# A change to a kernel

A Trainium2 kernel in Tile. Each change is traced through the code before it is run; then its result is given, and at the end why.

## The inputs

From the reference program:

~~~python
D_MODEL = 1024
BATCH = 1
SEQ = 1024
DEPTH = 2
DEC_BATCH = 1
DEC_SEQ = 1024
PAST_LEN = 128
GRID_W = 64
HEAD_DIM = 64
N_MIXERS = 4
GROUP_W = D_MODEL // N_MIXERS
N_HEADS_G = GROUP_W // HEAD_DIM
N_KV = 2
REP = N_HEADS_G // N_KV
KV_W = N_KV * HEAD_DIM
D_MIX = N_MIXERS * GROUP_W
RWKV_DECAY_RANK = 64
RWKV_A_RANK = 64
RWKV_SHIFT_W = 3 * GROUP_W + RWKV_DECAY_RANK + RWKV_A_RANK
LRU_C = 8.0
LRU_BLOCKS = 4
LRU_BLK = GROUP_W // LRU_BLOCKS
CONV_W = 4
CONV_LEFT = 2
Q_BLOCK = 128
WINDOW = 128
ROPE_THETA = 10000.0
NORM_EPS = 1e-6
GN_EPS = 64e-5
NEG = -1e30
A_W = RWKV_SHIFT_W + GROUP_W
B_W = GROUP_W + 2 * KV_W + GROUP_W
C_W = 2 * GROUP_W
D_W = GROUP_W + 2 * KV_W + GROUP_W
D_IN = A_W + B_W + C_W + D_W
kernel_name = "hybrid_bidir_parallel_heads_encoder"
_drawn_inputs = setup_inputs
def setup_inputs(seed: int = 0) -> dict:
    key = jax.random.key(seed)
    ks = jax.random.split(key, 24)
    L, G = DEPTH, GROUP_W
    nrm = lambda k, s: jax.random.normal(k, s, jnp.float32)
    a_target = jax.random.uniform(ks[20], (L, 2, G), jnp.float32, 0.9, 0.999)
    a_base = a_target ** (1.0 / LRU_C)
    lam = jnp.log(a_base) - jnp.log1p(-a_base)
    return {
        "x_prompt": nrm(ks[0], (BATCH, SEQ, D_MODEL)),
        "x_sample": nrm(ks[1], (DEC_BATCH, DEC_SEQ, D_MODEL)),
        "norm_g": 1.0 + 0.02 * nrm(ks[2], (L, D_MODEL)),
        "w_in": nrm(ks[3], (L, D_MODEL, D_IN)) * D_MODEL ** -0.5,
        "w_out": nrm(ks[4], (L, D_MIX, D_MODEL)) * D_MIX ** -0.5,
        "rwkv_shift": jax.random.uniform(ks[5], (L, 2, RWKV_SHIFT_W), jnp.float32, 0.0, 0.5),
        "rwkv_w0": jax.random.uniform(ks[6], (L, 2, G), jnp.float32, -6.0, 1.0),
        "rwkv_w_up": 0.1 * nrm(ks[7], (L, 2, RWKV_DECAY_RANK, G)),
        "rwkv_a0": 0.5 * nrm(ks[8], (L, 2, G)),
        "rwkv_a_up": 0.5 * RWKV_A_RANK ** -0.5 * nrm(ks[9], (L, 2, RWKV_A_RANK, G)),
        "rwkv_k_k": 0.85 + 0.02 * nrm(ks[10], (L, G)),
        "rwkv_k_a": 1.0 + 0.02 * nrm(ks[11], (L, G)),
        "rwkv_r_k": 0.1 * nrm(ks[12], (L, N_HEADS_G, HEAD_DIM)),
        "rwkv_ln_g": 1.0 + 0.02 * nrm(ks[13], (L, G)),
        "rwkv_ln_b": 0.02 * nrm(ks[14], (L, G)),
        "attn_q_norm": 1.0 + 0.02 * nrm(ks[15], (L, HEAD_DIM)),
        "attn_k_norm": 1.0 + 0.02 * nrm(ks[16], (L, HEAD_DIM)),
        "lru_conv_w": CONV_W ** -0.5 * nrm(ks[17], (L, CONV_W, G)),
        "lru_conv_b": 0.02 * nrm(ks[18], (L, G)),
        "lru_gate_w": LRU_BLK ** -0.5 * nrm(ks[19], (L, 2, 2, LRU_BLOCKS, LRU_BLK, LRU_BLK)),
        "lru_gate_b": 0.02 * nrm(ks[21], (L, 2, 2, G)),
        "lru_lambda": lam,
        "swa_sink": nrm(ks[22], (L, N_HEADS_G)),
        "final_g": 1.0 + 0.02 * nrm(ks[23], (D_MODEL,)),
    }
def setup_inputs(seed=0):
    import zlib
    import numpy as np
    out = dict(_drawn_inputs(seed))
    spreads = {}
    factors = {'rwkv_w_up': 3.346,
     'rwkv_k_k': 6.481,
     'rwkv_k_a': 5.482,
     'rwkv_ln_g': 7.083,
     'rwkv_ln_b': 6.307,
     'attn_q_norm': 8.0,
     'attn_k_norm': 8.0,
     'lru_gate_b': 26.206,
     'swa_sink': 6.403,
     'final_g': 8.435}
    for name, (base, spread) in spreads.items():
        noise = np.random.default_rng([zlib.crc32(name.encode()), seed]).standard_normal(out[name].shape)
        drawn = base * np.exp(spread * noise) if base else spread * noise
        out[name] = __import__('jax').numpy.asarray(drawn.astype(out[name].dtype))
    for name, factor in factors.items():
        out[name] = (out[name] * factor).astype(out[name].dtype)
    return out
~~~

## The kernel

This version passes the check below. Parts that the changes do not touch are left out, as marked.

~~~python
import math
from contextlib import ExitStack
import concourse.bass as bass
import concourse.tile as tile
from concourse import mybir
from concourse._compat import with_exitstack
F32 = mybir.dt.float32
F32R = mybir.dt.float32r
I32 = mybir.dt.int32
AF = mybir.ActivationFunctionType
ALU = mybir.AluOpType
AX = mybir.AxisListType
PSUM = bass.MemoryType.PSUM
DRAM = bass.MemoryType.DRAM
T = 1024
D = 1024
DEPTH = 2
ND = D // 128
NT = T // 128
CH = 64
NCH = T // CH
HT = T // 2
HC = NCH // 2
A_OFF, B_OFF, C_OFF, D_OFF = 0, 1152, 1920, 2432
ZA, ZB, ZD, ZC, ZN = 0, 7, 11, 15, 17
SC = -0.5 * math.exp(-0.5)
KEXP = 0.5 * CH * math.exp(-0.5)
LN2 = math.log(2.0)
R_NORM, R_SH0, R_SH1, R_W0, R_A0, R_KK, R_KA, R_RK = 0, 8, 15, 22, 26, 30, 32, 34
R_LNG, R_LNB, R_CW, R_CB, R_GB, R_LAM, R_ALL = 36, 38, 40, 48, 50, 58, 62
X_C0, X_HW0, X_HA0, X_KA2, X_RK, X_HGB, X_LA, X_NLA, X_ALL = 0, 7, 11, 15, 17, 19, 27, 31, 35
BUFS = {"halo": 2, "tp": 7, "ar": 4, "y": 2, "e": 7, "h": 16, "oh": 16}
class Trunk:
    def __init__(self, ctx, tc, w):
        self.tc, self.nc, self.w = tc, tc.nc, w
        pool = lambda name, bufs, **kw: ctx.enter_context(tc.tile_pool(name=name, bufs=bufs, **kw))
        self.const = pool("const", 1)
        self.par = pool("par", 2)
        self.smp = pool("small", 2)
        self.wp = pool("w", 2)
        self.pjp = pool("pj", 2, space=PSUM)
        self.pxp = pool("px", 3, space=PSUM)
        self.pap = pool("pa", 3, space=PSUM)
        self.drp = pool("dr", 1, space=DRAM)
        self.n = 0
    def nm(self, s):
        self.n += 1
        return f"{s}_{self.n}"
    def t(self, pool, tag, shape=(128, HT), dt=F32, **kw):
        if tag in BUFS:
            kw["bufs"] = BUFS[tag]
        return pool.tile(list(shape), dt, tag=tag, name=self.nm(tag), **kw)
    def small(self, s, shape, dt=F32):
        return self.t(self.smp, s, shape, dt)
    def px(self, shape=(128, 512)):
        return self.t(self.pxp, "px", shape)
    def pa(self, shape=(128, 512)):
        return self.t(self.pap, "pa", shape)
    def pj(self, shape=(128, 512)):
        return self.t(self.pjp, "pj", shape)
    def load(self, out, src):
        self.nc.sync.dma_start(out=out, in_=src)
    def mm(self, out, lhsT, rhs, start=True, stop=True, skip=False):
        if skip:
            self.nc.tensor.matmul(out=out, lhsT=lhsT, rhs=rhs, start=start, stop=stop, skip_group_check=True)
        else:
            self.nc.tensor.matmul(out=out, lhsT=lhsT, rhs=rhs, start=start, stop=stop)
    def load_consts(self):
        nc, w, c = self.nc, self.w, self.const
        self.ident = c.tile([128, 128], F32, name="ident")
        self.load(self.ident, w["c_ident"])
        self.identr = c.tile([128, 128], F32R, name="identr")
        nc.vector.tensor_copy(out=self.identr, in_=self.ident)
        self.ident2 = c.tile([128, CH], F32, name="ident2")
        self.load(self.ident2[0:64], w["c_ident"][0:64, 0:64])
        self.load(self.ident2[64:128], w["c_ident"][0:64, 0:64])
        self.bb = c.tile([128, 128], F32, name="bb")
        self.load(self.bb, w["c_bb"])
        self.bones = c.tile([128, 2], F32, name="bones")
        self.load(self.bones, w["c_bones"])
        self.ones = c.tile([128, 64], F32, name="ones")
        nc.vector.memset(self.ones, 1.0)
        self.onesr = c.tile([128, 128], F32R, name="onesr")
        nc.vector.tensor_copy(out=self.onesr, in_=self.ones[:, 0:1].to_broadcast([128, 128]))
        self.gmask = c.tile([128, 2, 2, CH], F32, name="gmask")
        self.load(self.gmask, w["c_gmask"])
        self.rst = [c.tile([128, NT], F32, name=f"rst{s}") for s in range(2)]
        self.smask = c.tile([128, HT], F32, name="smask")
        nc.vector.memset(self.smask, 1.0)
        nc.vector.memset(self.smask.rearrange("p (c t) -> p c t", t=CH)[:, :, 0:1], 0.0)
        self.cb = c.tile([128, 4], F32, name="cb")
# ... lines 92 to 94 left out
    def load_layer(self, l):
        nc, w = self.nc, self.w
        L = {"l": l}
        rows = self.t(self.par, "rows", (R_ALL, 128))
        def put(r, src):
            self.load(rows[r:r + src.shape[0], :], src)
        v1 = lambda a: a.rearrange("(k p) -> k p", p=128)
# ... lines 102 to 116 left out
        pt = self.px((128, R_ALL))
# ... lines 118 to 139 left out
        v.reciprocal(out=sp[:, 3], in_=sp[:, 3])
# ... lines 141 to 158 left out
        return L
    def rsqrt(self, x, shape, tag):
        v = self.nc.vector
        y = self.small(tag + "y", shape)
        t = self.small(tag + "t", shape)
        v.tensor_scalar(out=t.bitcast(I32), in0=x.bitcast(I32), scalar1=1, scalar2=None, op0=ALU.logical_shift_right)
        v.tensor_scalar(out=y.bitcast(I32), in0=t.bitcast(I32), scalar1=-1, scalar2=0x5F3759DF, op0=ALU.mult,
                        op1=ALU.add)
        for _ in range(3):
            v.scalar_tensor_tensor(out=t, in0=y, scalar=-0.5, in1=y, op0=ALU.mult, op1=ALU.mult)
            v.tensor_tensor(out=t, in0=t, in1=x, op=ALU.mult)
            v.scalar_tensor_tensor(out=y, in0=t, scalar=1.5, in1=y, op0=ALU.add, op1=ALU.mult)
        return y
    def rms_stat(self, acc, st):
        nc = self.nc
        pst = self.px((128, NT))
        for i in range(NT):
            self.mm(pst[:, i:i + 1], acc[:, 128 * i:128 * i + 128], self.ones[:, 0:1])
        ms = self.small("ms", (128, NT))
        nc.vector.tensor_scalar(out=ms, in0=pst, scalar1=1.0 / D, scalar2=1e-6, op0=ALU.mult, op1=ALU.add)
        r = self.rsqrt(ms, (128, NT), "rms")
        nc.vector.tensor_copy(out=st, in_=r)
    def add_sq(self, pool, acc, x, first):
        nc = self.nc
        if first:
            nc.scalar.activation(out=acc, in_=x, func=AF.Square)
        else:
            sq = self.t(pool, "sq")
            nc.scalar.activation(out=sq, in_=x, func=AF.Square)
            nc.gpsimd.tensor_tensor(out=acc, in0=sq, in1=acc, op=ALU.add)
    def split(self, src, hi, lo):
        self.nc.scalar.copy(out=hi, in_=src)
        self.nc.vector.tensor_tensor(out=lo, in0=src, in1=hi.bitcast(F32), op=ALU.subtract)
    def load_x_first(self, x, xdram, st):
        nc = self.nc
        with self.tc.tile_pool(name=self.nm("xf"), bufs=2) as pool:
# ... lines 195 to 216 left out
        for half in range(2):
# ... lines 218 to 236 left out
    def proj(self, wsrc, c0, h, cb):
        nc = self.nc
        ps = [self.pj() for _ in range(2)]
# ... lines 240 to 253 left out
        for half in range(2):
            cb(half, ps[half])
    def proj_store(self, pool, wsrc, c0, h, dst):
        def cb(half, p):
            m = self.t(pool, "m2")
            self.nc.scalar.copy(out=m, in_=p)
            self.load(dst[:, HT * half:HT * half + HT], m)
        self.proj(wsrc, c0, h, cb)
    def proj_gate(self, pool, wsrc, c0, h, dst):
        def cb(half, p):
            m = self.t(pool, "m2")
            self.nc.scalar.activation(out=m, in_=p, func=AF.Tanh, scale=0.5)
            self.nc.vector.scalar_tensor_tensor(out=m, in0=m, scalar=1.0, in1=p, op0=ALU.add, op1=ALU.mult)
            self.load(dst[:, HT * half:HT * half + HT], m)
        self.proj(wsrc, c0, h, cb)
    def a_load(self, pool, zd, blk, hf, L, tag):
# ... lines 270 to 282 left out
        return o
    def tok(self, dst, src):
        p = self.pa((128, HC, CH))
        for j in range(HC):
            for hs in (slice(0, 64), slice(64, 128)):
                self.mm(p[hs, j], src(j)[hs], self.ident[hs, hs])
        self.nc.scalar.copy(out=dst, in_=p)
    def a_stage(self, pool, zd, bd, p, hf, L, S):
        nc, par, x = self.nc, L["par"], L["x"]
        col = lambda t, i: t[:, i:i + 1]
        H = [slice(0, 64), slice(64, 128)]
# ... lines 294 to 300 left out
        sq = self.t(pool, "tp")
# ... lines 302 to 309 left out
        nc.scalar.copy(out=ex, in_=rs.unsqueeze(3).to_broadcast([128, 4, 2, 64]))
# ... lines 311 to 316 left out
        P = {"vt": vt, "k": k, "r": r, "kk": kk}
# ... lines 318 to 331 left out
    def a_prep_dir(self, pool, p, d, k, r, wa, kk, L, P):
# ... lines 333 to 336 left out
        H = [slice(0, 64), slice(64, 128)]
        tp = lambda: self.t(pool, "tp")
        th, tau = tp(), tp()
        for (b0, dst, bias) in ((0, th, X_HW0), (64, tau, X_HA0)):
# ... lines 341 to 357 left out
        ar = self.t(pool, "ar", (128, HC, 3, CH))
# ... lines 359 to 400 left out
    def a_inverse(self, pool, P):
# ... lines 402 to 404 left out
        NL = [P["nl", 0], P["nl", 1]]
# ... lines 406 to 409 left out
        sq = lambda t: t.rearrange("p n t -> p (n t)")[0:64, 0:1024].rearrange("p (s t) -> p s t", t=32)
# ... lines 411 to 413 left out
        nc.scalar.copy(out=m[0:32], in_=n0[0:32])
# ... lines 415 to 432 left out
        B = [(slice(64 * h, 64 * h + 32), slice(64 * h + 32, 64 * h + 64)) for h in range(2)]
        px = self.pa((128, HC, 32))
# ... lines 435 to 440 left out
        po = self.pa((128, HC, 32))
# ... lines 442 to 451 left out
    def a_post(self, pool, P, hf, S):
        nc = self.nc
        H = [slice(0, 64), slice(64, 128)]
        for d in range(2):
# ... lines 456 to 458 left out
            for g in range(2):
                xq = xs[:, 512 * g:512 * g + 512].rearrange("p (n x t) -> p n x t", x=2, t=CH)
                na, kt = P["na", d, g], P["kt", d, g]
                pf = self.pa((128, 4, 2, CH))
                for j in range(4):
                    for hs in H:
                        self.mm(pf[hs, j], nl[hs, 4 * g + j, 0], na[hs, j])
                nc.scalar.copy(out=xq, in_=pf)
                for (i, dst) in ((0, kt), (1, ar[:, 4 * g:4 * g + 4, 1:3])):
                    pw = self.pa((128, 4, 2, CH))
                    for j in range(4):
                        for hs in H:
                            self.mm(pw[hs, j], xq[hs, j, i], nl[hs, 4 * g + j, 1:3])
                    fl = lambda t: t.rearrange("p n x t -> p n (x t)")
                    nc.vector.tensor_tensor(out=fl(dst), in0=fl(dst), in1=fl(pw), op=ALU.subtract)
        vt = P["vt"]
        for d in range(2):
            pz = self.pa((128, HC, CH))
            for c in range(HC):
                for hs in H:
                    self.mm(pz[hs, c], P["kt", d, c // 4][hs, c % 4, 1], vt[hs, c])
            for g in range(2):
                c0 = HC * hf + 4 * g
                if d == 0:
                    nc.scalar.copy(out=S["z"][c0 // 4][:, :, 0], in_=pz[:, 4 * g:4 * g + 4])
                else:
                    nc.scalar.copy(out=S["z"][(12 - c0) // 4][:, ::-1, 1], in_=pz[:, 4 * g:4 * g + 4])
        py = self.pa((128, HC, CH))
        for d in range(2):
            for c in range(HC):
                for hs in H:
                    self.mm(py[hs, c], P["kt", d, c // 4][hs, c % 4, 0], vt[hs, c], start=d == 0 and c == 0,
                            stop=d == 1, skip=True)
        y = self.t(pool, "y", (128, HC, CH))
        nc.scalar.copy(out=y, in_=py)
        S["y", hf] = y
    def a_steps(self, S):
        nc = self.nc
        H = [slice(0, 64), slice(64, 128)]
        z = lambda i: S["z"][i // 4][:, i % 4]
        am = lambda d, c: S["am", d, c // HC][:, c % HC]
        for i in range(1, NCH - 1):
            zp = self.pa((128, 2, CH))
            for d in range(2):
                c = NCH - 1 - i if d else i
                for hs in H:
                    self.mm(zp[hs, d], am(d, c)[hs, 2], z(i - 1)[hs, d])
            nc.vector.tensor_tensor(out=z(i), in0=z(i), in1=zp, op=ALU.add)
        for hf in range(2):
            py = self.pa((128, HC, CH))
            first = True
            for j in range(HC):
                c = HC * hf + j
                for d, i in ((0, c - 1), (1, NCH - 2 - c)):
                    if i >= 0:
                        for hs in H:
                            self.mm(py[hs, j], am(d, c)[hs, 1], z(i)[hs, d], start=first, stop=True, skip=True)
                        first = False
            y = S["y", hf]
            nc.vector.tensor_tensor(out=y, in0=y, in1=py, op=ALU.add)
    def a_out(self, pool, S, p, L, bd, od):
        nc, par = self.nc, L["par"]
        b3 = lambda t: t.unsqueeze(2).to_broadcast([128, HC, CH])
        for hf in range(2):
            y = S["y", hf]
            mu = self.small("mu", (128, HC))
            nc.vector.tensor_reduce(out=mu, in_=y, axis=AX.X, op=ALU.add)
            nc.vector.tensor_scalar(out=mu, in0=mu, scalar1=1.0 / CH, scalar2=None, op0=ALU.mult)
            nc.vector.tensor_tensor(out=y, in0=y, in1=b3(mu), op=ALU.subtract)
            sq = self.t(pool, "tp", (128, HC, CH))
            nc.scalar.activation(out=sq, in_=y, func=AF.Square)
            va = self.small("va", (128, HC))
            nc.vector.tensor_reduce(out=va, in_=sq, axis=AX.X, op=ALU.add)
            nc.vector.tensor_scalar(out=va, in0=va, scalar1=1.0 / CH, scalar2=64e-5, op0=ALU.mult, op1=ALU.add)
            rs = self.rsqrt(va, (128, HC), "gn")
            nc.vector.tensor_tensor(out=y, in0=y, in1=b3(rs), op=ALU.mult)
            pt = self.pa((128, HC, CH))
            for j in range(HC):
                for hs in (slice(0, 64), slice(64, 128)):
                    self.mm(pt[hs, j], y[hs, j], self.ident[hs, hs])
            o = sq.rearrange("p c t -> p (c t)")
            nc.scalar.activation(out=o, in_=pt.rearrange("p c t -> p (c t)"), func=AF.Identity,
                                 scale=par[:, R_LNG + p:R_LNG + p + 1], bias=par[:, R_LNB + p:R_LNB + p + 1])
            yf = y.rearrange("p c t -> p (c t)")
            self.load(yf, bd[hf])
            nc.gpsimd.tensor_tensor(out=o, in0=o, in1=yf, op=ALU.add)
            self.load(od[:, HT * hf:HT * hf + HT], o)
    def mixer_a(self, zd, L, od):
        with self.tc.tile_pool(name=self.nm("a"), bufs=1) as pool:
# ... lines 548 to 550 left out
            L = dict(L, up=up)
            for p in range(2):
                S = {"z": [self.t(pool, f"z{q}", (128, 4, 2, CH)) for q in range(4)]}
                bd = [self.t(self.drp, "bd", (128, HT), bufs=4) for _ in range(2)]
                for hf in range(2):
                    self.a_stage(pool, zd, bd[hf], p, hf, L, S)
                self.a_steps(S)
                self.a_out(pool, S, p, L, bd, od[p])
    def mixer_c(self, zd, L, od):
        nc, par, x = self.nc, L["par"], L["x"]
        col = lambda t, i: t[:, i:i + 1]
        with self.tc.tile_pool(name=self.nm("c"), bufs=1) as pool:
            big = lambda tag, bufs=1: self.t(pool, tag, (128, T), bufs=bufs)
            gw = self.t(pool, "gw", (128, 4, 2, 128))
            nc.gpsimd.memset(gw, 0.0)
            for q in range(2):
                self.load(gw[64 * q:64 * q + 64, :, :, 64 * q:64 * q + 64],
# ... lines 568 to 610 left out
    def rope_table(self, pool, L, i):
        nc = self.nc
        rope = self.t(pool, "b", (128, 2, NT, 64))
        self.load(rope, self.w["c_rope"])
        rt = self.t(pool, "b", (128, 2, NT, 64))
        g = L["gn"][:, i]
        nc.vector.tensor_tensor(out=rt[:, 0], in0=rope[:, 0], in1=g.unsqueeze(1).to_broadcast([128, NT, 64]),
                                op=ALU.mult)
        gs = g.rearrange("p (h two k) -> p h two k", two=2, k=16)
        o = rt[:, 1].rearrange("p n (h two k) -> p n h two k", two=2, k=16)
        r = rope[:, 1].rearrange("p n (h two k) -> p n h two k", two=2, k=16)
        for a in range(2):
            nc.vector.tensor_tensor(out=o[:, :, :, a, :], in0=r[:, :, :, a, :],
                                    in1=gs[:, :, 1 - a, :].unsqueeze(1).to_broadcast([128, NT, 2, 16]), op=ALU.mult)
        return rt
    def head_norm_rope(self, pool, x, nt, nh, t0, rt):
        nc = self.nc
        n = nt * nh
        f = x.rearrange("p n h j -> p (n h) j")
        sq = self.t(pool, "b", (128, n, 64))
        nc.scalar.activation(out=sq, in_=f, func=AF.Square)
        ss = self.small("hss", (128, n))
        nc.vector.tensor_reduce(out=ss, in_=sq, axis=AX.X, op=ALU.add)
        nc.vector.tensor_scalar(out=ss, in0=ss, scalar1=1.0 / 64, scalar2=1e-6, op0=ALU.mult, op1=ALU.add)
        rs = self.rsqrt(ss, (128, n), "hn")
        nc.vector.tensor_tensor(out=f, in0=f, in1=rs.unsqueeze(2).to_broadcast([128, n, 64]), op=ALU.mult)
        t2 = sq.rearrange("p (n h) (b two k) -> p n h b two k", h=nh, two=2, k=16)
        xs = x.rearrange("p n h (b two k) -> p n h b two k", two=2, k=16)
        sn = rt[:, 1, t0:t0 + nt].rearrange("p n (b two k) -> p n b two k", two=2, k=16)
        for hh in range(nh):
            for a in range(2):
                nc.gpsimd.tensor_tensor(out=t2[:, :, hh, :, a, :], in0=xs[:, :, hh, :, 1 - a, :],
                                        in1=sn[:, :, :, a, :], op=ALU.mult)
        nc.vector.tensor_tensor(out=x, in0=x, in1=rt[:, 0, t0:t0 + nt].unsqueeze(2).to_broadcast([128, nt, nh, 64]),
                                op=ALU.mult)
        nc.vector.tensor_tensor(out=f, in0=f, in1=sq, op=ALU.add)
    def to_tokens(self, raws, dst, n, ps):
        nc = self.nc
        w = 128 * len(raws)
        for i0 in range(0, NT, n):
            p = ps()
            for j in range(n):
                for b, raw in enumerate(raws):
                    nc.tensor.transpose(out=p[:, w * j + 128 * b:w * j + 128 * b + 128],
                                        in_=raw[:, 128 * (i0 + j):128 * (i0 + j) + 128], identity=self.ident)
            nc.scalar.copy(out=dst(i0), in_=p[:, 0:w * n])
    def diag(self, out, x):
        n = x.shape[1]
        self.nc.gpsimd.tensor_tensor(out=out, in0=self.ident.unsqueeze(1).to_broadcast([128, n, 128]),
                                     in1=x.unsqueeze(2).to_broadcast([128, n, 128]), op=ALU.mult)
    def put_max(self, pool, mr, qb, ps):
        for r in range(2):
            for half in range(2):
                dg = self.t(pool, "e", (128, 4, 128), F32R)
                self.diag(dg, mr[:, r, 4 * half:4 * half + 4].bitcast(F32))
                p = ps()
                self.mm(p, self.onesr, dg.rearrange("p n q -> p (n q)"))
                self.nc.scalar.mul(out=qb[r][64:65, HT * half:HT * half + HT], in_=p[64:65], mul=-1.0)
    def finish_head_pair(self, pool, po, pd, out):
        nc = self.nc
        rec = self.t(pool, "e")
        nc.vector.reciprocal(out=rec, in_=pd)
        t = self.t(pool, "e")
        nc.vector.tensor_tensor(out=t, in0=rec, in1=po, op=ALU.mult)
        self.load(out, t)
    def mixer_bd(self, zd, L, od):
        with self.tc.tile_pool(name=self.nm("b"), bufs=15) as pool:
            self.mixer_b(pool, zd, L, od[2:4])
            self.mixer_d(pool, zd, L, od[6:8])
    def mixer_b(self, pool, zd, L, od):
        raws = []
        for i in range(4):
            r = self.t(pool, "b", (128, T))
            self.load(r, zd[ZB + i])
            raws.append(r)
        q = [self.t(pool, "b", (128, 4, 4, 64)) for _ in range(2)]
        k, v = self.t(pool, "b", (128, NT, 2, 64)), self.t(pool, "b", (128, NT, 2, 64))
        flat = lambda t: t.rearrange("p n h j -> p (n h j)")
        self.to_tokens(raws[0:2], lambda i: flat(q[i // 4][:, i % 4:i % 4 + 2]), 2, self.px)
        self.to_tokens(raws[2:3], lambda i: flat(k[:, i:i + 4]), 4, self.px)
        self.to_tokens(raws[3:4], lambda i: flat(v[:, i:i + 4]), 4, self.px)
        rt = self.rope_table(pool, L, 0)
        for i in range(2):
            self.head_norm_rope(pool, q[i], 4, 4, 4 * i, rt)
        self.head_norm_rope(pool, k, NT, 2, 0, self.rope_table(pool, L, 1))
        for g in range(2):
            self.attn_b(pool, q, k, v, g, od)
    def stack_b(self, pool, q, k, g):
        nc = self.nc
        qa = [self.t(pool, "b", (128, T), F32R) for _ in range(2)]
        qb = [self.t(pool, "b", (128, T), F32R) for _ in range(2)]
        ka, kb = self.t(pool, "b", (128, T), F32R), self.t(pool, "b", (128, T), F32R)
        nc.gpsimd.memset(kb[64:65].bitcast(F32), 1.0)
        for half in range(2):
            s = slice(HT * half, HT * half + HT)
            qd = [self.t(pool, "e", (128, 4, 128)) for _ in range(2)]
            for r in range(2):
                nc.vector.tensor_copy(out=qd[r].rearrange("p n (u j) -> p n u j", u=2),
                                      in_=q[half][:, :, 2 * g + r].unsqueeze(2).to_broadcast([128, 4, 2, 64]))
            kd = self.t(pool, "e", (128, 4, 128))
            nc.vector.tensor_copy(out=kd.rearrange("p n (u j) -> p n u j", u=2),
                                  in_=k[:, 4 * half:4 * half + 4, g].unsqueeze(2).to_broadcast([128, 4, 2, 64]))
            for r in range(2):
                p = self.px()
                for j in range(4):
                    nc.tensor.transpose(out=p[:, 128 * j:128 * j + 128], in_=qd[r][:, j], identity=self.ident)
                nc.scalar.copy(out=qa[r][:, s], in_=p)
                nc.vector.tensor_tensor(out=qb[r][0:64, s], in0=p[0:64], in1=qa[r][0:64, s].bitcast(F32),
                                        op=ALU.subtract)
            p = self.px()
            for j in range(4):
                nc.tensor.transpose(out=p[:, 128 * j:128 * j + 128], in_=kd[:, j], identity=self.ident)
            nc.scalar.copy(out=ka[:, s], in_=p)
            nc.scalar.copy(out=kb[0:64, s], in_=p[0:64])
            nc.vector.tensor_tensor(out=ka[64:128, s], in0=p[64:128], in1=ka[64:128, s].bitcast(F32),
                                    op=ALU.subtract)
        return qa, qb, ka, kb
    def attn_b(self, pool, q, k, v, g, od):
        nc = self.nc
        qa, qb, ka, kb = self.stack_b(pool, q, k, g)
        mx = self.small("mxb", (128, 2, NT, 2))
        for r in range(2):
            for i in range(NT):
                for half in range(2):
                    p = self.px()
                    self.mm(p, qa[r][:, 128 * i:128 * i + 128], ka[:, 512 * half:512 * half + 512])
                    nc.vector.tensor_reduce(out=mx[:, r, i, half:half + 1], in_=p, axis=AX.X, op=ALU.max)
        mr = self.small("mrb", (128, 2, NT), F32R)
        nc.vector.tensor_tensor(out=mr, in0=mx[:, :, :, 0], in1=mx[:, :, :, 1], op=ALU.max)
        self.put_max(pool, mr, qb, self.px)
        for half in range(2):
            s = slice(512 * half, 512 * half + 512)
            po = self.pj()
            acc = [[None, None], [None, None]]
            for kt in range(NT):
                ks = slice(128 * kt, 128 * kt + 128)
                for r in range(2):
                    p = self.px()
                    self.mm(p, ka[:, ks], qa[r][:, s], stop=False)
                    self.mm(p, kb[0:65, ks], qb[r][0:65, s], start=False)
                    e = self.t(pool, "e")
                    nc.scalar.activation(out=e, in_=p, func=AF.Exp)
                    self.mm(po[64 * r:64 * r + 64], v[:, kt, g, :], e, start=kt == 0, stop=kt == NT - 1)
                    u = kt % 2
                    if acc[r][u] is None:
                        acc[r][u] = e
                    else:
                        (nc.gpsimd if u else nc.vector).tensor_tensor(out=acc[r][u], in0=e, in1=acc[r][u],
                                                                      op=ALU.add)
            pd = self.px()
            for u in range(2):
                for r in range(2):
                    self.mm(pd[64 * r:64 * r + 64], self.ones, acc[r][u], start=u == 0, stop=u == 1)
            self.finish_head_pair(pool, po, pd, od[g][:, s])
    def mixer_d(self, pool, zd, L, od):
        b = lambda dt=F32, shape=(128, T): self.t(pool, "b", shape, dt)
        vr = b()
        self.load(vr, zd[ZD + 3])
        v = b(shape=(128, NT, 2, 64))
        self.to_tokens([vr], lambda i: v[:, i:i + 4].rearrange("p n h j -> p (n h j)"), 4, self.px)
        for g in range(2):
            self.attn_d(b, pool, zd, v, g, L, od)
    def attn_d(self, b, pool, zd, v, g, L, od):
        nc = self.nc
        al = b(shape=(128, 2, 3 * 128))
        self.load(al, self.w["c_alibi"][:, 2 * g:2 * g + 2, :])
        alibi = b(F32R, (128, 2, 3 * 128))
        nc.gpsimd.tensor_copy(out=alibi, in_=al)
        def twice(src):
            t = b()
            for i in range(2):
                self.load(t[64 * i:64 * i + 64], src)
            return t
        kr = twice(zd[ZD + 2][64 * g:64 * g + 64])
        ka, kb = b(F32R), b(F32R)
        nc.gpsimd.memset(kb[64:65].bitcast(F32), 1.0)
        nc.scalar.copy(out=ka, in_=kr)
        nc.scalar.copy(out=kb[0:64], in_=kr[0:64])
        nc.vector.tensor_tensor(out=ka[64:128], in0=kr[64:128], in1=ka[64:128].bitcast(F32), op=ALU.subtract)
        qa, qb = [], []
        for r in range(2):
# ... lines 792 to 794 left out
            nc.vector.scalar_tensor_tensor(out=c[0:64], in0=qr[0:64], scalar=0.125, in1=a[0:64].bitcast(F32),
                                           op0=ALU.mult, op1=ALU.subtract)
            qa.append(a)
            qb.append(c)
        mx = self.small("mxd", (128, 2, NT))
        for r in range(2):
            for i in range(NT):
                lo, hi = max(i - 1, 0), min(i + 2, NT)
                n = 128 * (hi - lo)
                p = self.px()
                self.mm(p[:, :n], qa[r][:, 128 * i:128 * i + 128], ka[:, 128 * lo:128 * hi], stop=False)
                b0 = 128 * (lo - i + 1)
                self.mm(p[:, :n], self.identr, alibi[:, r, b0:b0 + n], start=False)
                nc.vector.tensor_reduce(out=mx[:, r, i:i + 1], in_=p[:, :n], axis=AX.X, op=ALU.max)
        sk = L["sink"][:, 2 * g:2 * g + 2].unsqueeze(2).to_broadcast([128, 2, NT])
        mr = self.small("mrd", (128, 2, NT), F32R)
        nc.vector.tensor_tensor(out=mr, in0=mx, in1=sk, op=ALU.max)
        es = self.small("es", (128, 2, NT))
        nc.vector.tensor_tensor(out=es, in0=sk, in1=mr.bitcast(F32), op=ALU.subtract)
        nc.scalar.activation(out=es, in_=es, func=AF.Exp)
        self.put_max(pool, mr, qb, self.px)
        acc = []
        for r in range(2):
            a = b()
            self.diag(a.rearrange("p (n q) -> p n q", q=128), es[:, r])
            acc.append(a)
        for half in range(2):
            s = slice(HT * half, HT * half + HT)
            po = self.pj()
            first = [True, True]
            k0, k1 = (0, NT // 2 + 1) if half == 0 else (NT // 2 - 1, NT)
            for kt in range(k0, k1):
                lo, hi = max(kt - 1, 4 * half), min(kt + 2, 4 * half + 4)
                n = 128 * (hi - lo)
                ks = slice(128 * kt, 128 * kt + 128)
                qs = slice(128 * lo, 128 * hi)
                b0 = 128 * (lo - kt + 1)
                for r in range(2):
                    p = self.px()
                    self.mm(p[:, :n], ka[:, ks], qa[r][:, qs], stop=False)
                    self.mm(p[:, :n], kb[0:65, ks], qb[r][0:65, qs], start=False, stop=False)
                    self.mm(p[:, :n], self.identr, alibi[:, r, b0:b0 + n], start=False)
                    e = self.t(pool, "e")
                    nc.scalar.activation(out=e[:, :n], in_=p[:, :n], func=AF.Exp)
                    o0 = 128 * lo - HT * half
                    self.mm(po[64 * r:64 * r + 64, o0:o0 + n], v[:, kt, g, :], e[:, :n], start=first[r],
                            stop=kt == k1 - 1, skip=True)
                    first[r] = False
                    nc.gpsimd.tensor_tensor(out=acc[r][:, qs], in0=e[:, :n], in1=acc[r][:, qs], op=ALU.add)
            pd = self.px()
            for r in range(2):
                self.mm(pd[64 * r:64 * r + 64], self.ones, acc[r][:, s])
            self.finish_head_pair(pool, po, pd, od[g][:, s])
    def out_proj(self, l, od, gd, xdram, st):
        nc = self.nc
        with self.tc.tile_pool(name=self.nm("o"), bufs=3) as pool:
            oh = []
            for d in range(ND):
                hi, lo = [self.t(pool, "oh", (128, T), F32R) for _ in range(2)]
                for half in range(2):
                    s = slice(HT * half, HT * half + HT)
                    t, g = self.t(pool, "m2"), self.t(pool, "m2")
                    self.load(t, od[d][:, s])
                    self.load(g, gd[d][:, s])
                    nc.vector.scalar_tensor_tensor(out=t, in0=t, scalar=0.5, in1=g, op0=ALU.mult, op1=ALU.mult)
                    self.split(t, hi[:, s], lo[:, s])
                oh.append((hi, lo))
            acc = self.t(pool, "acc", (128, T), bufs=1)
            for b in range(ND):
                def cb(half, p, b=b):
                    s = slice(HT * half, HT * half + HT)
                    xo = self.t(pool, "m2")
                    self.load(xo, xdram[b, :, s])
                    nc.vector.tensor_tensor(out=xo, in0=xo, in1=p, op=ALU.add)
                    self.load(xdram[b, :, s], xo)
                    if b == 0:
                        nc.scalar.activation(out=acc[:, s], in_=xo, func=AF.Square)
                    else:
                        nc.scalar.activation(out=xo, in_=xo, func=AF.Square)
                        nc.gpsimd.tensor_tensor(out=acc[:, s], in0=xo, in1=acc[:, s], op=ALU.add)
                self.proj(self.w["w_out"][l], 128 * b, oh, cb)
            self.rms_stat(acc, st)
    def final(self, xdram, st, y):
        nc = self.nc
        with self.tc.tile_pool(name=self.nm("f"), bufs=4) as pool:
            g = self.t(pool, "fg", (128, D), bufs=1)
            self.load(g, self.w["final_g"].rearrange("(o c) -> o c", o=1).to_broadcast([128, D]))
            for q in range(2):
                xs = []
                for j in range(4):
                    t = self.t(pool, "xf", (128, T), bufs=8)
                    self.load(t, xdram[4 * q + j])
                    xs.append(t)
                for i in range(NT):
                    p = self.px()
# ... lines 890 to 897 left out
def trunk_kernel(ctx: ExitStack, tc: tile.TileContext, w, xs, ys):
    k = Trunk(ctx, tc, w)
    k.load_consts()
    xd = [k.drp.tile([ND, 128, T], F32, tag=f"xd{s}", name=f"xd{s}") for s in range(2)]
    prev = None
    def finish(u):
        l, s, od, gd = u
        k.out_proj(l, od, gd, xd[s], k.rst[s])
        if l == DEPTH - 1:
            k.final(xd[s], k.rst[s], ys[s])
    for l in range(DEPTH):
        L = k.load_layer(l)
        for s in range(2):
# ... lines 911 to 916 left out
            with tc.tile_pool(name=k.nm("h"), bufs=5) as pool:
# ... lines 918 to 938 left out
_INS = ["x_prompt", "x_sample", "norm_g", "w_in", "w_out", "rwkv_shift", "rwkv_w0", "rwkv_w_up", "rwkv_a0",
        "rwkv_a_up", "rwkv_k_k", "rwkv_k_a", "rwkv_r_k", "rwkv_ln_g", "rwkv_ln_b", "attn_q_norm", "attn_k_norm",
        "lru_conv_w", "lru_conv_b", "lru_gate_w", "lru_gate_b", "lru_lambda", "swa_sink", "final_g"]
_OUTS = [((1, 1024, 1024), "float32"), ((1, 1024, 1024), "float32")]
# ... lines 943 to 968 left out
def kernel(**inputs):
# ... lines 970 to 974 left out
    for name, a in list((n, inputs[n]) for n in _INS) + list(_constants().items()):
        a = _np.ascontiguousarray(a)
        arrays[f"in_{name}_dram"] = a
        w[name] = nc.dram_tensor(f"in_{name}_dram", a.shape, mybir.dt.from_np(a.dtype), kind="ExternalInput").ap()
    outs = []
    for i, (shape, dtype) in enumerate(_OUTS):
        outs.append(nc.dram_tensor(f"out_{i}_dram", shape, mybir.dt.from_np(_np.dtype(dtype)), kind="ExternalOutput").ap())
# ... lines 982 to 986 left out
~~~

## The check

Each version is built for the chip and then run in the instruction-level simulator with its race detector on. The run must end, and the outputs must be finite and agree with the reference within bounds. A version can fail by a data race, a semaphore race, a deadlock, NaN or inf, wrong values, a read of memory that it has not written, or a refusal by the build. The simulator fills memory that was never written with NaN and refuses most reads of bytes that still belong to an earlier tile. Tile gives a tile its slot at its first write; tiles of one tag take their slots in the order in which the code first writes them, while other ready work may be reordered; a deadlock over slots is found when the kernel is built. The race detector takes semaphore waits and drains, with what follows from them, as order. Queue order serves between TensorE's matmuls and transposes, except in the row-tile case below; on another engine it does not order a compute instruction's write after an earlier compute instruction's read, whatever the distance. It also counts as data races, when nothing orders them, two engines on one PSUM bank and 32-partition quadrant, reads included; two matmuls from different row tiles of one tiling mode into one bank and quadrant; and two Pool instructions in which different Q7 cores both read or both write the same 16 partitions, the cores being counted from each operand's start partition. A wait on an engine's compute instruction covers its earlier compute instructions. Most reads of SBUF or PSUM bytes last written under another tensor's name are refused, padding included.

## Change 1, to the kernel above

~~~diff
--- before.py
+++ after.py
@@ -29,7 +29,7 @@
 R_NORM, R_SH0, R_SH1, R_W0, R_A0, R_KK, R_KA, R_RK = 0, 8, 15, 22, 26, 30, 32, 34
 R_LNG, R_LNB, R_CW, R_CB, R_GB, R_LAM, R_ALL = 36, 38, 40, 48, 50, 58, 62
 X_C0, X_HW0, X_HA0, X_KA2, X_RK, X_HGB, X_LA, X_NLA, X_ALL = 0, 7, 11, 15, 17, 19, 27, 31, 35
-BUFS = {"halo": 2, "tp": 7, "ar": 4, "y": 2, "e": 7, "h": 16, "oh": 16}
+BUFS = {"halo": 2, "tp": 5, "ao": 1, "ar": 4, "y": 2, "e": 7, "h": 16, "oh": 16}
 class Trunk:
     def __init__(self, ctx, tc, w):
         self.tc, self.nc, self.w = tc, tc.nc, w
@@ -40,7 +40,8 @@
         self.wp = pool("w", 2)
         self.pjp = pool("pj", 2, space=PSUM)
         self.pxp = pool("px", 3, space=PSUM)
-        self.pap = pool("pa", 3, space=PSUM)
+        self.pap = pool("pa", 2, space=PSUM)
+        self.psp = pool("ps", 1, space=PSUM)
         self.drp = pool("dr", 1, space=DRAM)
         self.n = 0
     def nm(self, s):
@@ -56,6 +57,8 @@
         return self.t(self.pxp, "px", shape)
     def pa(self, shape=(128, 512)):
         return self.t(self.pap, "pa", shape)
+    def pss(self, shape=(128, 512)):
+        return self.t(self.psp, "ps", shape)
     def pj(self, shape=(128, 512)):
         return self.t(self.pjp, "pj", shape)
     def load(self, out, src):
@@ -498,14 +501,14 @@
         z = lambda i: S["z"][i // 4][:, i % 4]
         am = lambda d, c: S["am", d, c // HC][:, c % HC]
         for i in range(1, NCH - 1):
-            zp = self.pa((128, 2, CH))
+            zp = self.pss((128, 2, CH))
             for d in range(2):
                 c = NCH - 1 - i if d else i
                 for hs in H:
                     self.mm(zp[hs, d], am(d, c)[hs, 2], z(i - 1)[hs, d])
             nc.vector.tensor_tensor(out=z(i), in0=z(i), in1=zp, op=ALU.add)
         for hf in range(2):
-            py = self.pa((128, HC, CH))
+            py = self.pss((128, HC, CH))
             first = True
             for j in range(HC):
                 c = HC * hf + j
@@ -525,14 +528,14 @@
             nc.vector.tensor_reduce(out=mu, in_=y, axis=AX.X, op=ALU.add)
             nc.vector.tensor_scalar(out=mu, in0=mu, scalar1=1.0 / CH, scalar2=None, op0=ALU.mult)
             nc.vector.tensor_tensor(out=y, in0=y, in1=b3(mu), op=ALU.subtract)
-            sq = self.t(pool, "tp", (128, HC, CH))
+            sq = self.t(pool, "ao", (128, HC, CH))
             nc.scalar.activation(out=sq, in_=y, func=AF.Square)
             va = self.small("va", (128, HC))
             nc.vector.tensor_reduce(out=va, in_=sq, axis=AX.X, op=ALU.add)
             nc.vector.tensor_scalar(out=va, in0=va, scalar1=1.0 / CH, scalar2=64e-5, op0=ALU.mult, op1=ALU.add)
             rs = self.rsqrt(va, (128, HC), "gn")
             nc.vector.tensor_tensor(out=y, in0=y, in1=b3(rs), op=ALU.mult)
-            pt = self.pa((128, HC, CH))
+            pt = self.pss((128, HC, CH))
             for j in range(HC):
                 for hs in (slice(0, 64), slice(64, 128)):
                     self.mm(pt[hs, j], y[hs, j], self.ident[hs, hs])
@@ -653,7 +656,15 @@
                 for b, raw in enumerate(raws):
                     nc.tensor.transpose(out=p[:, w * j + 128 * b:w * j + 128 * b + 128],
                                         in_=raw[:, 128 * (i0 + j):128 * (i0 + j) + 128], identity=self.ident)
-            nc.scalar.copy(out=dst(i0), in_=p[:, 0:w * n])
+            d = dst(i0)
+            src = p[:, 0:w * n]
+            if len(d.shape) == 4:
+                src = src.rearrange("p (n h j) -> p n h j", n=n, j=64)
+            nc.scalar.copy(out=d, in_=src)
+    def values(self, pool):
+        v = self.t(pool, "v", (128, NT, 2, 65), bufs=1)
+        self.nc.gpsimd.memset(v[:, :, :, 64:65], 1.0)
+        return v
     def diag(self, out, x):
         n = x.shape[1]
         self.nc.gpsimd.tensor_tensor(out=out, in0=self.ident.unsqueeze(1).to_broadcast([128, n, 128]),
@@ -666,15 +677,28 @@
                 p = ps()
                 self.mm(p, self.onesr, dg.rearrange("p n q -> p (n q)"))
                 self.nc.scalar.mul(out=qb[r][64:65, HT * half:HT * half + HT], in_=p[64:65], mul=-1.0)
-    def finish_head_pair(self, pool, po, pd, out):
-        nc = self.nc
-        rec = self.t(pool, "e")
-        nc.vector.reciprocal(out=rec, in_=pd)
-        t = self.t(pool, "e")
-        nc.vector.tensor_tensor(out=t, in0=rec, in1=po, op=ALU.mult)
-        self.load(out, t)
+    def finish_head_pair(self, pool, po, es, out):
+        nc = self.nc
+        rec = self.small("rec", (128, 2, 4))
+        for r in range(2):
+            if es is None:
+                nc.vector.tensor_copy(out=rec[:, r], in_=po[r][:, :, 64])
+            else:
+                nc.vector.tensor_tensor(out=rec[:, r], in0=po[r][:, :, 64], in1=es[:, r], op=ALU.add)
+        nc.vector.reciprocal(out=rec, in_=rec)
+        t = self.t(pool, "e", (128, 4, 2, 64))
+        for r in range(2):
+            nc.vector.tensor_tensor(out=t[:, :, r], in0=po[r][:, :, 0:64],
+                                    in1=rec[:, r].unsqueeze(2).to_broadcast([128, 4, 64]), op=ALU.mult)
+        p = self.px()
+        for n in range(4):
+            nc.tensor.transpose(out=p[:, 128 * n:128 * n + 128], in_=t[:, n].rearrange("p r j -> p (r j)"),
+                                identity=self.ident)
+        o = self.t(pool, "e")
+        nc.scalar.copy(out=o, in_=p)
+        self.load(out, o)
     def mixer_bd(self, zd, L, od):
-        with self.tc.tile_pool(name=self.nm("b"), bufs=15) as pool:
+        with self.tc.tile_pool(name=self.nm("b"), bufs=13) as pool:
             self.mixer_b(pool, zd, L, od[2:4])
             self.mixer_d(pool, zd, L, od[6:8])
     def mixer_b(self, pool, zd, L, od):
@@ -684,11 +708,11 @@
             self.load(r, zd[ZB + i])
             raws.append(r)
         q = [self.t(pool, "b", (128, 4, 4, 64)) for _ in range(2)]
-        k, v = self.t(pool, "b", (128, NT, 2, 64)), self.t(pool, "b", (128, NT, 2, 64))
+        k, v = self.t(pool, "b", (128, NT, 2, 64)), self.values(pool)
         flat = lambda t: t.rearrange("p n h j -> p (n h j)")
         self.to_tokens(raws[0:2], lambda i: flat(q[i // 4][:, i % 4:i % 4 + 2]), 2, self.px)
         self.to_tokens(raws[2:3], lambda i: flat(k[:, i:i + 4]), 4, self.px)
-        self.to_tokens(raws[3:4], lambda i: flat(v[:, i:i + 4]), 4, self.px)
+        self.to_tokens(raws[3:4], lambda i: v[:, i:i + 4, :, 0:64], 4, self.px)
         rt = self.rope_table(pool, L, 0)
         for i in range(2):
             self.head_norm_rope(pool, q[i], 4, 4, 4 * i, rt)
@@ -728,20 +752,25 @@
     def attn_b(self, pool, q, k, v, g, od):
         nc = self.nc
         qa, qb, ka, kb = self.stack_b(pool, q, k, g)
-        mx = self.small("mxb", (128, 2, NT, 2))
+        mr = self.small("mrb", (128, 2, NT), F32R)
+        run = self.t(pool, "run", (128, HT + 2 * NT), bufs=1)
         for r in range(2):
             for i in range(NT):
+                ps = []
                 for half in range(2):
                     p = self.px()
                     self.mm(p, qa[r][:, 128 * i:128 * i + 128], ka[:, 512 * half:512 * half + 512])
-                    nc.vector.tensor_reduce(out=mx[:, r, i, half:half + 1], in_=p, axis=AX.X, op=ALU.max)
-        mr = self.small("mrb", (128, 2, NT), F32R)
-        nc.vector.tensor_tensor(out=mr, in0=mx[:, :, :, 0], in1=mx[:, :, :, 1], op=ALU.max)
+                    ps.append(p)
+                e = self.t(pool, "e")
+                nc.scalar.copy(out=e, in_=ps[0])
+                o = 2 * NT - 1 - NT * r - i
+                nc.vector.tensor_tensor_scan(out=run[:, o:o + HT], data0=ps[1], data1=e, initial=-3e38, op0=ALU.max,
+                                             op1=ALU.max)
+        nc.vector.tensor_copy(out=mr.rearrange("p r n -> p (r n)"), in_=run[:, HT:HT + 2 * NT][:, ::-1])
         self.put_max(pool, mr, qb, self.px)
         for half in range(2):
             s = slice(512 * half, 512 * half + 512)
-            po = self.pj()
-            acc = [[None, None], [None, None]]
+            po = [self.pj((128, 4, 65)) for _ in range(2)]
             for kt in range(NT):
                 ks = slice(128 * kt, 128 * kt + 128)
                 for r in range(2):
@@ -750,24 +779,16 @@
                     self.mm(p, kb[0:65, ks], qb[r][0:65, s], start=False)
                     e = self.t(pool, "e")
                     nc.scalar.activation(out=e, in_=p, func=AF.Exp)
-                    self.mm(po[64 * r:64 * r + 64], v[:, kt, g, :], e, start=kt == 0, stop=kt == NT - 1)
-                    u = kt % 2
-                    if acc[r][u] is None:
-                        acc[r][u] = e
-                    else:
-                        (nc.gpsimd if u else nc.vector).tensor_tensor(out=acc[r][u], in0=e, in1=acc[r][u],
-                                                                      op=ALU.add)
-            pd = self.px()
-            for u in range(2):
-                for r in range(2):
-                    self.mm(pd[64 * r:64 * r + 64], self.ones, acc[r][u], start=u == 0, stop=u == 1)
-            self.finish_head_pair(pool, po, pd, od[g][:, s])
+                    for n in range(4):
+                        self.mm(po[r][:, n], e[:, 128 * n:128 * n + 128], v[:, kt, g, :], start=kt == 0 and n == 0,
+                                stop=kt == NT - 1, skip=True)
+            self.finish_head_pair(pool, po, None, od[g][:, s])
     def mixer_d(self, pool, zd, L, od):
         b = lambda dt=F32, shape=(128, T): self.t(pool, "b", shape, dt)
         vr = b()
         self.load(vr, zd[ZD + 3])
-        v = b(shape=(128, NT, 2, 64))
-        self.to_tokens([vr], lambda i: v[:, i:i + 4].rearrange("p n h j -> p (n h j)"), 4, self.px)
+        v = self.values(pool)
+        self.to_tokens([vr], lambda i: v[:, i:i + 4, :, 0:64], 4, self.px)
         for g in range(2):
             self.attn_d(b, pool, zd, v, g, L, od)
     def attn_d(self, b, pool, zd, v, g, L, od):
@@ -813,14 +834,9 @@
         nc.vector.tensor_tensor(out=es, in0=sk, in1=mr.bitcast(F32), op=ALU.subtract)
         nc.scalar.activation(out=es, in_=es, func=AF.Exp)
         self.put_max(pool, mr, qb, self.px)
-        acc = []
-        for r in range(2):
-            a = b()
-            self.diag(a.rearrange("p (n q) -> p n q", q=128), es[:, r])
-            acc.append(a)
         for half in range(2):
             s = slice(HT * half, HT * half + HT)
-            po = self.pj()
+            po = [self.pj((128, 4, 65)) for _ in range(2)]
             first = [True, True]
             k0, k1 = (0, NT // 2 + 1) if half == 0 else (NT // 2 - 1, NT)
             for kt in range(k0, k1):
@@ -836,15 +852,11 @@
                     self.mm(p[:, :n], self.identr, alibi[:, r, b0:b0 + n], start=False)
                     e = self.t(pool, "e")
                     nc.scalar.activation(out=e[:, :n], in_=p[:, :n], func=AF.Exp)
-                    o0 = 128 * lo - HT * half
-                    self.mm(po[64 * r:64 * r + 64, o0:o0 + n], v[:, kt, g, :], e[:, :n], start=first[r],
-                            stop=kt == k1 - 1, skip=True)
-                    first[r] = False
-                    nc.gpsimd.tensor_tensor(out=acc[r][:, qs], in0=e[:, :n], in1=acc[r][:, qs], op=ALU.add)
-            pd = self.px()
-            for r in range(2):
-                self.mm(pd[64 * r:64 * r + 64], self.ones, acc[r][:, s])
-            self.finish_head_pair(pool, po, pd, od[g][:, s])
+                    for i in range(lo, hi):
+                        self.mm(po[r][:, i - 4 * half], e[:, 128 * (i - lo):128 * (i - lo) + 128], v[:, kt, g, :],
+                                start=first[r], stop=kt == min(i + 1, NT - 1), skip=True)
+                        first[r] = False
+            self.finish_head_pair(pool, po, es[:, :, 4 * half:4 * half + 4], od[g][:, s])
     def out_proj(self, l, od, gd, xdram, st):
         nc = self.nc
         with self.tc.tile_pool(name=self.nm("o"), bufs=3) as pool:
~~~

### Trace

1. The diff, hunk by hunk.
- `BUFS`: tag `tp` 7 to 5 slots; new tag `ao`, 1 slot.
- PSUM pools: `pa` 3 to 2; new pool `ps`, 1 slot, with helper `pss`.
- `a_steps`: `zp`, `py` move to `ps`.
- `a_out`: `sq` to `ao`, `pt` to `ps`.
- `to_tokens`: a 4-D destination gets a rearranged source. New `values`: tile `v` (128, 8, 2, 65), 1 slot, column 64 set to 1.0.
- `finish_head_pair`: denominator from column 64 of `po[r]`, four transposes into `px`, two `e` tiles.
- `mixer_bd`: pool default 15 to 13.
- `mixer_b`, `mixer_d`: `v` from `values`.
- `attn_b`: row max through `tensor_tensor_scan` into `run`; two `pj` tiles (128, 4, 65) with swapped matmul operands.
- `attn_d`: `acc` and `pd` removed; same `po` form.

2. PSUM banks: pj 2 + px 3 + pa 2 + ps 1 = 8, the number the Trainium skill, "PSUM — Partial Sum Buffer", gives. A `po` tile is 4·65·4 = 1040 bytes, inside one bank. Both are live with `pj` at 2 slots, which fits.

3. `ps` with one slot. Each `zp` is read only by the add into `z(i)`, and the next `zp` needs that `z(i)` anyway. `py` for hf = 1 follows the add for hf = 0; `pt` follows both. The chain is linear. `ao`: `sq` of hf = 0 ends with the store to `od`, which needs nothing from hf = 1. No cycle.

4. `pa` with two slots, printed lines. In `a_post`, `pf` is copied out before `pw`, each `pw` is consumed by its subtract, `pz` and `py` by their copies. In `a_inverse`, `px` and `po` are two tiles. The lines that decide how many `tp` tiles (now 5) and `pa` tiles are live in `a_stage`, `a_prep_dir` and `a_inverse` are left out; a slot deadlock there can be neither shown nor excluded.

5. Tag `b` at 13 in `mixer_b`. First writes in order: raws 1–4, q0, q1, k (7), rope, rt (9), two `sq` (11), rope, rt (13), `sq` for k as the 14th. By then the raws are free, since their readers are the `to_tokens` transposes, which need no later `b` tile. In `stack_b`, q0, q1, k plus six tiles make 9 live. For g = 1 six more: 4 free slots at once, the rest when g = 0 finishes, which depends on nothing in g = 1. In `attn_d`: vr, al, alibi, kr, ka, kb, and by the names at lines 792–794 (left out) three per r, 12 at most. Fits within 13.

6. Tag `v`, one slot: `mixer_d`'s memset needs `attn_b` g = 1 to release it, and that code precedes it. Space: two `b` slots of 4096 bytes go (8192); `v` 8·130·4 = 4160 and `run` 528·4 = 2112 come (6272). Pool `a` loses 4096 and gains 2048. Both shrink.

7. Writers of `v`. `to_tokens` with n = 4, w = 128: `src` is 512 columns viewed as (4, 2, 64), matching `v[:, i:i + 4, :, 0:64]` for i = 0, 4. The GpSimd memset covers column 64 in SBUF, legal for that engine. All 65 columns of `v[:, kt, g, :]` are written under that name before the matmuls.

8. The scan, by hand. `o = 15 - 8r - i`. For (0,0): o = 15, columns 15..526, final maximum at 526. For (0,1): o = 14, final at 525. For (0,7): o = 8, final at 519. For (1,0): o = 7, final at 518. For (1,7): o = 0, final at 511. In general the final column is o + 511 = 526 − j with j = 8r + i. A later scan ends one column lower and so leaves earlier finals intact.

9. Scan operands: `data0=ps[1]` in PSUM, `data1=e` in SBUF, one PSUM input, which the PSUM page cited in step 2 allows. Two `px` tiles of three are live; `ps[0]` is read by ScalarE and `ps[1]` by VectorE, in different banks. Successive scans overlap in `run`; they are writes to one tile under Tile's dependency tracking.

10. The read of the maxima: `run[:, HT:HT + 2 * NT][:, ::-1]` is columns 512..527 reversed, so `mr` element j takes column 527 − j. The finals lie at 526 − j, columns 511..526. Is column 527 written? `run` has 528 columns; the highest written is 15 + 511 = 526, from step 8. No other line writes `run`. So `mr[:, 0, 0]` reads column 527, which no instruction writes under the name `run`, on all 128 partitions, at the first `attn_b` call (l = 0, s = 0, g = 0). Elements j = 1..15 receive the maximum of j − 1, and the final at 511 is dropped.

11. What that read meets. Pool `b` is opened per call, while pools `h`, `a`, `c`, `xf` and `o` are scoped likewise and their space is reused. Either column 527 holds bytes last written under another tile's name, and the read is refused, or it is untouched. In the second case the bytes hold the NaN that the simulator fills in, which could surface if the read is not refused. In both cases the origin is a read of memory this tile has not written. Even without it, both norms carry a factor 8, scores are large, and a maximum from another query would overflow `Exp` or leave a zero denominator; that comes later than the copy.

12. Accumulation in `attn_b`. `start=kt == 0 and n == 0` clears the written-bits of the bank on all four quadrants (M = 128); n = 1..3 at kt = 0 find clear bits in their own columns and overwrite; kt = 1..7 add. This is the disjoint-columns idiom, and each r has its own bank.

13. Accumulation in `attn_d`. Half 0: kt = 0 covers i = 0,1; kt = 1 covers 0..2; kt = 2 covers 1..3; kt = 3 covers 2,3; kt = 4 covers 3. Half 1: kt = 3 covers i = 4; kt = 7 covers 6,7. `first[r]` falls after the first matmul, so each block is overwritten at its first visit and added to afterwards. `es[:, r]` of shape (128, 4) has queries on partitions, as `po` now has. The sink term matches the removed `diag`.

14. `finish_head_pair`. All PSUM reads of `po` are on VectorE with one PSUM input each. `t` is fully written over r = 0,1; the transposes put (r j) on partitions, the old layout of `od[g]`. The removed GpSimd adds wrote only `acc`, which is gone.

15. Weighing. The read of `run` column 527 is certain on every schedule once the build succeeds, and it precedes any NaN in `qb` or any wrong maximum. A slot deadlock from `tp` = 5 or `pa` = 2 would come earlier, at build, but rests on unprinted lines and is only possible. The remaining uncertainty is whether the unwritten bytes are refused or surface as NaN; with SBUF reused across scoped pools, refusal is the likelier. The forecast is a failure by reading unwritten or stale memory.

Verdict before the run: it reads memory that it has not written, or goes out of bounds (chance of passing: 2 in 100).

### Result

The version read memory that it had not written, or went out of bounds.

~~~text
RuntimeError: Attempt to read data for sbuf tensor run_914_5884 (id: 593) accessed memory that's potentially conflicting with
  - h_77_410 (line 53, id: 69)
~~~

## Trying a fix

Step 10 found it: `run_914_5884` is the `run` tile, and the refused bytes are its unwritten column 527, which still belong to `h_77_410`, an earlier tile. The copy's window must start one column lower, at `HT - 1`, so that element j reads its own maximum at 526 − j.

~~~diff
--- before.py
+++ after.py
@@ -767,5 +767,5 @@
                 nc.vector.tensor_tensor_scan(out=run[:, o:o + HT], data0=ps[1], data1=e, initial=-3e38, op0=ALU.max,
                                              op1=ALU.max)
-        nc.vector.tensor_copy(out=mr.rearrange("p r n -> p (r n)"), in_=run[:, HT:HT + 2 * NT][:, ::-1])
+        nc.vector.tensor_copy(out=mr.rearrange("p r n -> p (r n)"), in_=run[:, HT - 1:HT - 1 + 2 * NT][:, ::-1])
         self.put_max(pool, mr, qb, self.px)
         for half in range(2):
~~~

The copy now reads columns 511 to 526, all written by the sixteen scans, and each final value survives the later scans, which end lower. No tile size or slot count changes. The build already passed, so a slot deadlock is excluded. What could still show is a fault the stopped run hid: the new `po` accumulation, the one-slot `v`, or the transposes in `finish_head_pair`, none of which looks wrong by steps 6, 7 and 12 to 14. Chance of passing: 88 in 100.

The patched version passed the check.

The run confirms that the window 511 to 526 closes the stale read, and the outputs agree with the reference within bounds; the patched version was not run on a chip. The patch cures the fault: element j now takes its own maximum. No order is added and nothing of the change is given up. The faults that the forecast feared behind it did not show. Column 527 of `run` stays allocated, unwritten and unread.

## Why change 1 failed

The check sets the rule: most reads of bytes last written under another tensor's name are refused, padding included. For most reads, a tile's own writes have to cover every column that a slice of it reads, and a reader of running maxima has to use the columns where the scans end. Before the change, `tensor_reduce` wrote each maximum to `mx[:, r, i, half:half + 1]`, and the reader used the same indices, so no offset could slip.

By the code a chip would be harmed too (not run): element 0 would subtract leftover bytes and the others another query tile's maximum. A shift cancels in the softmax only while `Exp` neither overflows nor underflows, which norms scaled by 8.0 likely break.

The trace in hindsight. The forecast before the first run was right. Step 10 decided it, with the final columns of step 8. The message settles step 11's doubt: the read was refused and did not surface as NaN. Step 4's possible slot deadlock rested on left-out lines; the build succeeded, so `tp` 5 and `pa` 2 suffice. Step 5's count of three `b` tiles per r was inferred from names around left-out lines. The second fault, maxima shifted by one, came from the same slice and is absent from the patched version.

To carry over. When results are gathered from the last column of sliding, overlapping writes, compute the final column as offset + length − 1 for the first and last trips, and compare that range with both ends of the slice that reads them.
